# A change to a kernel

A Trainium2 kernel in Tile. Each change is traced through the code before it is run; then its result is given, and at the end why.

## The reference

~~~python
import jax, jax.numpy as jnp
from jax import lax
import numpy as np
D_MODEL = 1024
BATCH = 1
SEQ = 1024
DEPTH = 1
PLE_DIM = 256
HG_HEADS = 4
HG_DK = 128
HG_DV = 128
HG_KW = HG_HEADS * HG_DK
HG_VW = HG_HEADS * HG_DV
HG_CHUNK = 64
FOX_HEADS = 8
FOX_DH = 64
FOX_W = FOX_HEADS * FOX_DH
FOX_BLOCK = 128
D_FF = ((-(-8 * D_MODEL // 3) + 255) // 256) * 256
EPS = 1e-6
OFF_HG_Q = 0
OFF_HG_F = OFF_HG_Q + HG_KW
OFF_HG_I = OFF_HG_F + HG_KW
OFF_HG_G = OFF_HG_I + HG_VW
OFF_FOX_Q = OFF_HG_G + HG_VW
OFF_FOX_K = OFF_FOX_Q + FOX_W
OFF_FOX_V = OFF_FOX_K + FOX_W
OFF_FOX_F = OFF_FOX_V + FOX_W
OFF_GATE = OFF_FOX_F + FOX_HEADS
IN_COLS = OFF_GATE + 2 * D_MODEL
kernel_name = "hgrn2_fox_gated_hybrid"
def rms_norm(x, g):
    xf = x.astype(jnp.float32)
    y = xf * lax.rsqrt(jnp.mean(xf * xf, axis=-1, keepdims=True) + EPS)
    return (y * g.astype(jnp.float32)).astype(x.dtype)
def hgrn2_mixer(q, f_logit, i, g, lb, o_gain):
    B, S, _ = q.shape
    f32 = jnp.float32
    qf = jax.nn.silu(q.astype(f32))
    fg = lb + (1.0 - lb) * jax.nn.sigmoid(f_logit.astype(f32))
    kf = 1.0 - fg
    logf = jnp.log(fg)
    vf = i.astype(f32)
    n = S // HG_CHUNK
    def to_chunks(t, d):
        return t.reshape(B, n, HG_CHUNK, HG_HEADS, d).transpose(1, 0, 3, 2, 4)
    qc = to_chunks(qf, HG_DK)
    kc = to_chunks(kf, HG_DK)
    vc = to_chunks(vf, HG_DV)
    bc = jnp.cumsum(to_chunks(logf, HG_DK), axis=3)
    causal = jnp.tril(jnp.ones((HG_CHUNK, HG_CHUNK), dtype=bool))[:, :, None]
    def step(state, xs):
        qt, kt, vt, bt = xs
        inter = jnp.einsum('bhtc,bhcv->bhtv', qt * jnp.exp(bt), state)
        diff = bt[:, :, :, None, :] - bt[:, :, None, :, :]
        decay = jnp.exp(jnp.where(causal, diff, -jnp.inf))
        scores = jnp.einsum('bhtc,bhsc,bhtsc->bhts', qt, kt, decay)
        intra = jnp.einsum('bhts,bhsv->bhtv', scores, vt)
        b_last = bt[:, :, -1:, :]
        new_state = (jnp.exp(b_last[:, :, 0, :])[..., None] * state
                     + jnp.einsum('bhsc,bhsv->bhcv', kt * jnp.exp(b_last - bt), vt))
        return new_state, inter + intra
    s0 = jnp.zeros((B, HG_HEADS, HG_DK, HG_DV), f32)
    _, o = lax.scan(step, s0, (qc, kc, vc, bc))
    o = o.transpose(1, 0, 3, 2, 4).reshape(B, S, HG_HEADS, HG_DV)
    o = rms_norm(o, o_gain).reshape(B, S, HG_VW)
    o = o * jax.nn.silu(g.astype(f32))
    return o.astype(q.dtype)
def forgetting_attention(q, k, v, f_logit, f_bias, q_gain, k_gain):
    B, S, _ = q.shape
    f32 = jnp.float32
    def heads(t):
        return t.reshape(B, S, FOX_HEADS, FOX_DH).transpose(0, 2, 1, 3)
    qh = rms_norm(heads(q), q_gain).astype(f32)
    kh = rms_norm(heads(k), k_gain).astype(f32)
    vh = heads(v)
    logf = jax.nn.log_sigmoid(f_logit.astype(f32) + f_bias.astype(f32))
    c = jnp.cumsum(logf, axis=1).transpose(0, 2, 1)
    scale = FOX_DH ** -0.5
    outs = []
    for blk in range(S // FOX_BLOCK):
        t0 = blk * FOX_BLOCK
        t1 = t0 + FOX_BLOCK
        s = jnp.einsum('bhtd,bhsd->bhts', qh[:, :, t0:t1], kh[:, :, :t1]) * scale
        s = s + c[:, :, t0:t1, None] - c[:, :, None, :t1]
        mask = (t0 + jnp.arange(FOX_BLOCK))[:, None] >= jnp.arange(t1)[None, :]
        s = jnp.where(mask, s, -jnp.inf)
        pr = jax.nn.softmax(s, axis=-1).astype(vh.dtype)
        outs.append(jnp.einsum('bhts,bhsd->bhtd', pr, vh[:, :, :t1]))
    o = jnp.concatenate(outs, axis=2)
    return o.transpose(0, 2, 1, 3).reshape(B, S, FOX_W)
def setup_inputs(seed: int = 0) -> dict:
    key = jax.random.key(seed)
    ks = jax.random.split(key, 24)
    f32 = jnp.float32
    def w(k, shape, fan_in):
        return jax.random.normal(k, shape, f32) * (fan_in ** -0.5)
    def gain(k, shape):
        return 1.0 + 0.02 * jax.random.normal(k, shape, f32)
    return {
        "x": jax.random.normal(ks[0], (BATCH, SEQ, D_MODEL), f32),
        "p": jax.random.normal(ks[1], (DEPTH, BATCH, SEQ, PLE_DIM), f32),
        "norm_mix_g": gain(ks[2], (DEPTH, D_MODEL)),
        "w_in": w(ks[3], (DEPTH, D_MODEL, IN_COLS), D_MODEL),
        "hg_lb_logits": 0.1 * jax.random.normal(ks[4], (DEPTH + 1, HG_KW), f32),
        "hg_onorm_g": gain(ks[5], (DEPTH, HG_DV)),
        "fox_f_bias": jax.random.uniform(ks[6], (DEPTH, FOX_HEADS), f32, minval=1.0, maxval=4.0),
        "fox_q_norm_g": gain(ks[7], (DEPTH, FOX_DH)),
        "fox_k_norm_g": gain(ks[8], (DEPTH, FOX_DH)),
        "w_branch_a": w(ks[9], (DEPTH, HG_VW, D_MODEL), HG_VW),
        "w_branch_b": w(ks[10], (DEPTH, FOX_W, D_MODEL), FOX_W),
        "w_out": w(ks[11], (DEPTH, D_MODEL, D_MODEL), D_MODEL),
        "norm_ffn_g": gain(ks[12], (DEPTH, D_MODEL)),
        "w_ffn_gate": w(ks[13], (DEPTH, D_MODEL, D_FF), D_MODEL),
        "w_ffn_up": w(ks[14], (DEPTH, D_MODEL, D_FF), D_MODEL),
        "w_ffn_down": w(ks[15], (DEPTH, D_FF, D_MODEL), D_FF),
        "norm_ple_g": gain(ks[16], (DEPTH, D_MODEL)),
        "w_ple_gate": w(ks[17], (DEPTH, D_MODEL, D_MODEL), D_MODEL),
        "w_ple_proj": w(ks[18], (DEPTH, PLE_DIM, D_MODEL), PLE_DIM),
    }
def reference(x, p, norm_mix_g, w_in, hg_lb_logits, hg_onorm_g, fox_f_bias, fox_q_norm_g,
              fox_k_norm_g, w_branch_a, w_branch_b, w_out, norm_ffn_g, w_ffn_gate, w_ffn_up,
              w_ffn_down, norm_ple_g, w_ple_gate, w_ple_proj):
    lower_bounds = jnp.cumsum(jax.nn.softmax(hg_lb_logits.astype(jnp.float32), axis=0), axis=0)
    for layer in range(DEPTH):
        h = rms_norm(x, norm_mix_g[layer])
        z = h @ w_in[layer]
        y_a = hgrn2_mixer(z[..., OFF_HG_Q:OFF_HG_F], z[..., OFF_HG_F:OFF_HG_I],
                          z[..., OFF_HG_I:OFF_HG_G], z[..., OFF_HG_G:OFF_FOX_Q],
                          lower_bounds[layer], hg_onorm_g[layer])
        y_b = forgetting_attention(z[..., OFF_FOX_Q:OFF_FOX_K], z[..., OFF_FOX_K:OFF_FOX_V],
                                   z[..., OFF_FOX_V:OFF_FOX_F], z[..., OFF_FOX_F:OFF_GATE],
                                   fox_f_bias[layer], fox_q_norm_g[layer], fox_k_norm_g[layer])
        gate_a = jax.nn.sigmoid(z[..., OFF_GATE:OFF_GATE + D_MODEL])
        gate_b = jax.nn.sigmoid(z[..., OFF_GATE + D_MODEL:IN_COLS])
        merged = gate_a * (y_a @ w_branch_a[layer]) + gate_b * (y_b @ w_branch_b[layer])
        x = x + merged @ w_out[layer]
        hf = rms_norm(x, norm_ffn_g[layer])
        x = x + (jax.nn.silu(hf @ w_ffn_gate[layer]) * (hf @ w_ffn_up[layer])) @ w_ffn_down[layer]
        hp = rms_norm(x, norm_ple_g[layer])
        x = x + jax.nn.sigmoid(hp @ w_ple_gate[layer]) * (p[layer] @ w_ple_proj[layer])
    return x
_drawn_inputs = setup_inputs
def setup_inputs(seed=0):
    import zlib
    import numpy as np
    out = dict(_drawn_inputs(seed))
    spreads = {}
    factors = {'norm_mix_g': 5.052,
     'hg_lb_logits': 8.0,
     'hg_onorm_g': 7.57,
     'fox_q_norm_g': 8.0,
     'fox_k_norm_g': 8.0,
     'norm_ffn_g': 14.751,
     'norm_ple_g': 200.0,
     'w_ple_gate': 22.848,
     'p': 8.0,
     'w_ple_proj': 8.0}
    for name, (base, spread) in spreads.items():
        noise = np.random.default_rng([zlib.crc32(name.encode()), seed]).standard_normal(out[name].shape)
        drawn = base * np.exp(spread * noise) if base else spread * noise
        out[name] = __import__('jax').numpy.asarray(drawn.astype(out[name].dtype))
    for name, factor in factors.items():
        out[name] = (out[name] * factor).astype(out[name].dtype)
    return out
~~~

## The kernel

This version passes the check below. Parts that the changes do not touch are left out, as marked.

~~~python
import math
from contextlib import ExitStack
import numpy as np
import concourse.bass as bass
import concourse.tile as tile
from concourse import mybir
F32 = mybir.dt.float32
R = mybir.dt.float32r
U8 = mybir.dt.uint8
BF = mybir.dt.bfloat16
AF = mybir.ActivationFunctionType
ALU = mybir.AluOpType
AX = mybir.AxisListType
PSUM = bass.MemoryType.PSUM
DRAM = bass.MemoryType.DRAM
P = 128
T = 1024
D = 1024
KT = D // P
HALF = 512
D_FF = 2816
NFF = D_FF // P
NPAIR = NFF // 2
HG_HEADS = 4
PAIRS = 4
EPS = 1e-6
NEG = -1.0e30
WIDE = 17 * 64
PAD = 72
LEVELS = (64, 32, 16, 8, 4, 2, 1)
BIG = 2.0 ** 64
TINY = 2.0 ** -40
U_IN = 0
N_IN = 44
U_BR = U_IN + N_IN
U_OUT = U_BR + 8
U_GATE = U_OUT + 8
U_UP = U_GATE + NFF
U_DOWN = U_UP + NFF
U_PG = U_DOWN + NFF
U_PP = U_PG + 8
N_UNITS = U_PP + 2
C_ID, C_ONE, C_BLK, C_NH, C_SM = 0, 128, 129, 131, 163
S_MIX, S_FFN, S_PLE, S_LB, S_ON, S_GQ, S_GK, S_FB = 0, 8, 16, 24, 32, 33, 34, 35
N_SM = 43
GATES_BEFORE = ((7, 2), (18, 2), (22, 2))
NS = 6 + 2 + 3 + 1
NZ = 3
NW = 6
N_CONST = C_SM + N_SM
M_NAT, M_DIAG, M_TR, N_MASK = 896, 1024, 1280, 1408
def layer(ctx, tc, xT, pT, wts, wf_in, consts, masks, outT):
    nc = tc.nc
    dma = nc.sync.dma_start
    act = nc.scalar.activation
    tt = nc.vector.tensor_tensor
    stt = nc.vector.scalar_tensor_tensor
    ptt = nc.gpsimd.tensor_tensor
    pts = nc.gpsimd.tensor_scalar
    mm = nc.tensor.matmul
    const = ctx.enter_context(tc.tile_pool(name="const", bufs=1))
    const.tile([P, PAD], F32, name="pad")
    edge = ctx.enter_context(tc.tile_pool(name="edge", bufs=1, side="right"))
    edge.tile([P, 120], F32, name="edge")
    xpool = ctx.enter_context(tc.tile_pool(name="xpool", bufs=32))
    wpool = ctx.enter_context(tc.tile_pool(name="wpool", bufs=3))
    psum = ctx.enter_context(tc.tile_pool(name="psum", bufs=2, space=PSUM))
    dram = ctx.enter_context(tc.tile_pool(name="dram", bufs=1, space=DRAM))
    def bank(tag, bufs):
        return psum.tile([P, HALF], F32, tag=tag, bufs=bufs, name=f"ps_{tag}")
# ... lines 71 to 73 left out
    cf = const.tile([P, N_CONST], F32, name="cf")
# ... lines 75 to 81 left out
    def wide(tag, dt, bufs=None):
        return wpool.tile([P, WIDE], dt, tag=tag, bufs=bufs, name=tag)
    def fetch(u):
        if u not in raws:
            t = wide("raw", F32, 2)
            raws[u] = t[:, 0:D]
            if u in (16, 17):
                raws[u] = t[:, 0:4 * 264]
                v = raws[u].rearrange("p (k c) -> p k c", c=264)
                dma(v[:, :, 0:256], wts[u].rearrange("p (k c) -> p k c", c=256))
                dma(v[:, :, 256:264],
                    wf_in.rearrange("p (k c) -> p k c", c=8)[:, (u - 16) * 4:(u - 15) * 4])
            else:
                dma(raws[u], wts[u])
    def prep(u, pool=None, tag="w", bufs=None):
        if u in splits:
            return
        fetch(u)
        raw = raws.pop(u)
        if pool is None:
            hi, lo = [wide(t, R)[:, 0:raw.shape[1]] for t in ("whi", "wlo")]
        else:
            hi, lo = [pool.tile([P, D], R, tag=tag + t, name=t, bufs=bufs) for t in ("hi", "lo")]
        nc.scalar.copy(hi, raw)
        tt(lo, raw, hi.bitcast(F32), ALU.subtract)
        splits[u] = (hi, lo)
# ... lines 108 to 121 left out
    def weight(u, ahead=2):
        for i in range(pos[u], min(pos[u] + ahead + 1, len(order))):
            if (order[i] < U_GATE) == (u < U_GATE):
                prep(order[i])
        return splits.pop(u)
    def mm3(ps, w, x, k, first, last, more=False):
        mm(ps, w[0], x[0], start=first, stop=False, skip_group_check=more)
        mm(ps, w[0], x[1], start=False, stop=False, skip_group_check=more)
        mm(ps, w[1], x[0], start=False, stop=last, skip_group_check=more)
    def project(u, xs, banks):
        hi, lo = weight(u)
        for h in range(2):
            n = len(xs[h])
            for k in range(n):
                s = slice(k * P, (k + 1) * P)
                mm3(banks[h], (hi[:, s], lo[:, s]), xs[h][k], k, k == 0, k == n - 1)
    def split_scaled(src, gain, h):
        hi = xpool.tile([P, HALF], R, tag="x", name="xhi")
        lo = xpool.tile([P, HALF], R, tag="x", name="xlo")
        act(hi, src, AF.Copy if gain is None else AF.Identity,
            scale=1.0 if gain is None else gain)
        if gain is None:
            tt(lo, src, hi.bitcast(F32), ALU.subtract)
        else:
            stt(lo, src, gain, hi.bitcast(F32), ALU.mult, ALU.subtract)
        return hi, lo
    def broadcast_rows(r8, h, ps):
        for q in range(4):
            c = h * 4 + q
            nc.tensor.transpose(ps[:, q * P:(q + 1) * P],
                                r8[:, c:c + 1].broadcast_to([P, P]), ident)
    def rms_stats(acc, bank, tag="r8"):
        ps = bank()
        for b in range(8):
            mm(ps[:, b:b + 1], acc[:, b * P:(b + 1) * P], ones1, start=True, stop=True)
        nat = const.tile([P, 8], F32, tag="nat", name="nat")
        r8 = const.tile([P, 8], F32, tag=tag, name="r8")
        nc.vector.tensor_scalar(nat, ps[:, 0:8], 1.0 / D, EPS, ALU.mult, ALU.add)
        ptt(r8, nat, neghalf[:, 0:8], ALU.pow)
        return r8
    def rms_spread(r8, bank):
        rb = const.tile([P, T], F32, tag="rb", name="rb")
        for h in range(2):
            pr = bank()
            broadcast_rows(r8, h, pr)
            nc.scalar.copy(rb[:, h * HALF:(h + 1) * HALF], pr)
        return rb
    hv = lambda t, h: t[:, h * HALF:(h + 1) * HALF]
# ... lines 170 to 172 left out
    zpool = zstack.enter_context(tc.tile_pool(name="zpool", bufs=3, side="right"))
    dma(cf, consts)
    hstack = ExitStack()
    hg = hstack.enter_context(tc.tile_pool(name="hg", bufs=2, side="right"))
    page = lambda tag, bufs=None: hg.tile([P, T], F32, tag=tag, bufs=bufs, name=tag)
    w2 = lambda: hg.tile([P, HALF], F32, tag="w2", bufs=NW, name="w2")
    cm = hg.tile([P, 12 * P], U8, tag="cm", bufs=1, name="cm")
    def halves(t):
        return [hv(t, 0), hv(t, 1)]
    def skew(t, off, *dims):
        return bass.AP(t.tensor, t.offset + off, [list(t.ap[0])] + [list(d) for d in dims])
    hT = [[], []]
    hR = []
    acc = const.tile([P, T], F32, tag="rb", name="acc")
    def v_banks():
        return [zbank() for _ in range(3)] + [mbank() for _ in range(3)] + [abank() for _ in range(2)]
    def v_products(u, kk, k, banks, odd):
        hi, lo = splits[u]
        w = slice(kk * HALF, (kk + 1) * HALF)
# ... lines 192 to 202 left out
    raw = wide("raw", F32, 2)[:, 0:D]
    w0 = [wide(t, R)[:, 0:D] for t in ("whi", "wlo")]
    splits[order[0]] = w0
    for k in range(KT):
        xr = zpool.tile([P, T], F32, tag="z", name="xr") if k % 6 < 3 else page("w4", 3)
# ... lines 208 to 235 left out
    for c in range(8):
        t = w2() if c < 4 else hg.tile([P, HALF], F32, tag=("Kt", "Qt")[c % 2], name="vraw")
        (nc.scalar.copy if c % 2 else nc.vector.tensor_copy)(t, vb[c])
        vraw.append(t)
    mfa = zpool.tile([P, T], F32, tag="z", name="mfa")
    dma(mfa, masks[:, 0:T])
    mfb = zpool.tile([P, T], F32, tag="z", name="mfb")
# ... lines 243 to 245 left out
    identb = const.tile([P, P], BF, name="identb")
    nc.vector.tensor_copy(identb, ident)
    mnat = const.tile([P, P], BF, name="mnat")
    nc.vector.tensor_copy(mnat, mfa[:, M_NAT:M_NAT + P])
    mtr = const.tile([P, P], BF, name="mtr")
    nc.vector.tensor_copy(mtr, mfb[:, M_TR - T:M_TR - T + P])
    lb = const.tile([P, 4], F32, name="lb")
    oml = const.tile([P, 4], F32, name="oml")
    le = const.tile([P, 8], F32, name="le")
    lm = const.tile([P, 4], F32, name="lm")
# ... lines 256 to 264 left out
    gq8 = const.tile([P, 1], F32, name="gq8")
    nc.vector.tensor_scalar(gq8, sm[:, S_GQ:S_GQ + 1], 0.125, None, ALU.mult)
    def zproj(u, dst=None):
        hi, lo = weight(u)
        if dst is None:
            z = zpool.tile([P, T], F32, tag="z", name="z")
# ... lines 271 to 286 left out
    def defer(n, fn):
        deferred.append([n, fn])
    def run_deferred():
        for d in deferred:
            d[0] -= 1
        while deferred and deferred[0][0] <= 0:
            deferred.pop(0)[1]()
    def fill(n):
        debt[0] += n
        while debt[0] >= 1 and stream:
            debt[0] -= 1
            if next(stream[0], stream) is stream:
                stream.pop(0)
    def drain():
        debt[0] = 0.0
        while stream:
            fill(1)
        while deferred:
            deferred.pop(0)[1]()
        debt[0] = 0.0
    ya = dram.tile([HALF, T], F32, name="ya")
    yb = dram.tile([HALF, T], F32, name="yb")
    S = hg.tile([P, T], F32, tag="S", bufs=1, name="S")
# ... lines 310 to 313 left out
    def hg_project(h):
        Fp, Qp = page("F"), page("Q")
        yield from zproj(4 + h, halves(Fp))
        for i, _ in enumerate(zproj(h, halves(Qp))):
            if i == 2 * KT - 1:
                heads.append([Fp, Qp, page("b")])
            yield
# ... lines 321 to 342 left out
    def hg_project_gate(g):
        Gp = [page("G"), page("G")]
        gain.append([t.rearrange("p (c n d) -> p c n d", n=2, d=P) for t in Gp])
        for done in nproj(12 + 2 * g):
            for c, ps in done:
                act(Gp[c // 4][:, c % 4 * 256:c % 4 * 256 + 256], ps, AF.Identity,
                    scale=rx8[:, c:c + 1])
            yield
    def hg_decay(h, Fp, Qp, b):
        act(Fp, Fp, AF.Sigmoid)
        t = zpool.tile([P, T], F32, tag="z", name="t")
        act(t, Qp, AF.Sigmoid)
        nc.vector.tensor_scalar(Fp, Fp, oml[:, h:h + 1], lb[:, h:h + 1], ALU.mult, ALU.add)
        M = zpool.tile([P, T], F32, tag="z", name="M")
# ... lines 357 to 365 left out
        K = page("K", 1)
# ... lines 367 to 372 left out
    def hg_gain(Gp):
        for g in range(2):
            t = w2().rearrange("p (c d) -> p c d", d=P)
            act(t, Gp[g], AF.Sigmoid)
            tt(Gp[g], Gp[g], t, ALU.mult)
    tail = []
    def hg_mix(rate, h, K, bK, Fp, Qp, b):
        for li, hf in enumerate(LEVELS):
# ... lines 381 to 383 left out
            Kt = hg.tile([P, HALF], F32, tag="Kt", name="Kt")
            Qt = hg.tile([P, HALF], F32, tag="Qt", name="Qt")
# ... lines 386 to 433 left out
        E = page("w4", 3)
# ... lines 435 to 444 left out
        KH = hg.tile([P, 8, P], F32, tag="w4", bufs=3, name="KH")
# ... lines 446 to 453 left out
        el = const.tile([P, 8], F32, tag="el", name="el")
# ... lines 455 to 458 left out
        for g in range(2):
# ... lines 460 to 465 left out
            for q in range(n):
                c = g * 4 + q
                s = hg.tile([P, P], F32, tag="st", bufs=8, name="st")
# ... lines 469 to 473 left out
        nat = const.tile([P, 8], F32, tag="nat", name="nat")
        r8 = const.tile([P, 8], F32, tag="r8", name="r8")
# ... lines 476 to 494 left out
        def scale():
            Gp = [t[:, :, h % 2] for t in gain[h // 2]]
            if h + 1 < HG_HEADS:
                hg_gain(Gp)
            for g in range(2):
                yn.append(w2())
                for q in range(4):
                    c = g * 4 + q
                    qs = slice(q * P, (q + 1) * P)
                    stt(yn[g][:, qs], ob[g][:, qs], r8[:, c:c + 1], Gp[g][:, q], ALU.mult, ALU.mult)
        def finish():
            for g in range(2):
                ps = mbank()
                for q in range(4):
                    qs = slice(q * P, (q + 1) * P)
                    nc.tensor.transpose(ps[:, qs], yn[g][:, qs], ident)
                y = w2()
                act(y, ps, AF.Identity, scale=sm[:, S_ON:S_ON + 1])
                dma(ya[h * P:(h + 1) * P, g * HALF:(g + 1) * HALF], y)
# ... lines 514 to 522 left out
    qd = [dram.tile([PAIRS, P, T], F32, name="qd") for i in range(2)]
    crow = dram.tile([16, T], F32, name="crow")
    def fox_gates(fl):
        e = const.tile([P, 64], F32, name="fe")
# ... lines 527 to 547 left out
    def fox_project(g, i, half):
        gates = (g, i) == (0, 0)
        if gates:
            fl = const.tile([P, 64], F32, name="fl")
        for done in nproj(16 + 4 * i + 2 * g, 264 if gates else 256):
            for c, ps in done:
                if c % 4 == 0:
                    z = zpool.tile([P, T], F32, tag="z", name="zn")
# ... lines 556 to 562 left out
            if done and c % 4 == 3:
                ss = const.tile([P, 16], F32, tag="nat16", name="ss")
                r16 = const.tile([P, 16], F32, tag="r16", name="r16")
# ... lines 566 to 573 left out
                def store(c=c, z=z, r16=r16):
                    for h in range(2):
                        z3 = hv(z, h).rearrange("p (a d) -> p a d", d=64)
                        tt(z3, z3, r16[:, h * 8:h * 8 + 8].unsqueeze(2).broadcast_to([P, 8, 64]),
                           ALU.mult)
                    for n in range(2):
                        dma(qd[i][2 * g + n, :, c // 4 * HALF:c // 4 * HALF + HALF].rearrange(
                                "p (c d) -> p c d", d=P),
                            z.rearrange("p (c n d) -> p c n d", n=2, d=P)[:, :, n])
                defer(7, store)
            yield
    gd = dram.tile([NS * P, T], F32, name="gd")
    def gate_spill(n, pool):
        j, ab = gorder[n]
        t = [pool.tile([P, HALF], F32, tag="w2", bufs=NW if pool is hg else 4, name="gst") for h in range(2)]
        for i, _ in enumerate(zproj(28 + ab * 8 + j, t)):
            if i % KT == KT - 1:
                h = i // KT
                dma(gd[n * P:(n + 1) * P, h * HALF:(h + 1) * HALF], t[h])
            yield
    vhd = dram.tile([HG_HEADS, P, T], F32, name="vhd")
    vfd = dram.tile([2, PAIRS, P, T], F32, name="vfd")
    Fp, Qp = page("F"), page("Q")
    tiles = [(order[4], Fp), (order[5], Qp)]
    banks = []
    for i, (u, t) in enumerate(tiles):
        hi, lo = weight(u)
        for h in range(2):
# ... lines 602 to 608 left out
            if i == 0 and h == 1:
# ... lines 610 to 612 left out
                rr = const.tile([P, 8], F32, name="rr")
# ... lines 614 to 653 left out
    fstack = ExitStack()
    fx = fstack.enter_context(tc.tile_pool(name="fx", bufs=2, side="right", reuse_waits="tile"))
    f2 = lambda dt=F32: fx.tile([P, HALF], dt, tag="w2", bufs=4, name="w2")
    fb = lambda t: t.bitcast(F32)
    QA = [fx.tile([P, T], R, tag=f"QA{i}", bufs=1, name="QA") for i in range(2)]
    KA = [fx.tile([P, T], R, tag=f"KA{i}", bufs=1, name="KA") for i in range(2)]
    QB = [fx.tile([P, T], R, tag=f"QB{i}", bufs=1, name="QB") for i in range(2)]
    KB = [fx.tile([P, T], R, tag=f"KB{i}", bufs=1, name="KB") for i in range(2)]
    VH = fx.tile([P, 8 * 192], R, tag="VH", bufs=1, name="VH")
    VL = fx.tile([P, 8 * 192], R, tag="VL", bufs=1, name="VL")
# ... lines 664 to 668 left out
    staged = {}
    def fox_load(pr):
        for i in range(2):
            z = zpool.tile([P, T], F32, tag="z", name="zt")
            dma(z, qd[i][pr])
            staged[pr, i] = z
    def fox_norm(pr, i):
        z = staged[pr, i]
        hi = fx.tile([P, T], R, tag="stg", bufs=2, name="hi")
# ... lines 678 to 703 left out
    def fox_values(pr):
        for i, t in enumerate((VH, VL)):
            src = vfd[i, pr]
            f = fb(t)
            dma(f[:, 0:64], src[:, 0:64])
            dma(f[:, 1472:1536], src[:, 960:1024])
            dma(f[:, 128:1472].rearrange("p (n w) -> p n w", w=192)[:, :, 0:P],
                src[:, 64:960].rearrange("p (n w) -> p n w", w=P))
    def fox_mix(pr, steps, before):
# ... lines 713 to 715 left out
        u = const.tile([P, 16], F32, tag="u", name="u")
        u2 = const.tile([P, 8], F32, tag="u2", name="u2")
        for a in range(2):
            for b in range(8):
                tb = slice(b * P, (b + 1) * P)
                for g in range(1 if b < 4 else 2):
# ... lines 722 to 727 left out
                    if diag:
                        mm(ps[:, n - P:n], identb, mnat, start=False, stop=True)
                    dst = u[:, a * 8 + b:a * 8 + b + 1] if g == 0 else u2[:, a * 4 + b - 4:a * 4 + b - 3]
                    nc.vector.tensor_reduce(dst, ps[:, 0:n], axis=AX.X, op=ALU.max, negate=True)
                    if before:
                        before.pop(0)()
                    fill(0.6)
            tt(u[:, a * 8 + 4:a * 8 + 8], u[:, a * 8 + 4:a * 8 + 8], u2[:, a * 4:a * 4 + 4], ALU.min)
# ... lines 736 to 738 left out
        uh = fx.tile([16, P], R, tag="uh", bufs=1, name="uh")
        ul = fx.tile([16, P], R, tag="ul", bufs=1, name="ul")
# ... lines 741 to 746 left out
        LAG = 3
        HEAD = 0
        count = 0
        late = []
        for h in range(2):
# ... lines 752 to 754 left out
            def weigh():
                i, a, off, n, ph, pl = pend.pop(0)
                vs = slice(i * 192 + a * 64, i * 192 + a * 64 + P)
                mm(av[a][:, off:], VH[:, vs], ph[:, 0:n], start=i == 0, stop=False)
                mm(av[a][:, off:], VL[:, vs], ph[:, 0:n], start=False, stop=False)
                mm(av[a][:, off:], VH[:, vs], pl[:, 0:n], start=False, stop=i == nblk - 1)
            for i in range(nblk):
# ... lines 762 to 765 left out
                for a in range(2):
# ... lines 767 to 772 left out
                    p = fx.tile([P, HALF], F32, tag="p", bufs=2, name="p")
                    ph = fx.tile([P, HALF], R, tag="ph", bufs=3, name="ph")
                    pl = fx.tile([P, HALF], R, tag="pl", bufs=3, name="pl")
# ... lines 776 to 799 left out
            def divide(q, h=h, den=den, y=y):
                s = slice(q * P, (q + 1) * P)
                nc.vector.reciprocal(den[:, s], den[:, s])
                tt(y[:, s], y[:, s], den[:, s], ALU.mult)
                if q == 3:
                    dma(yb[pr * P:(pr + 1) * P, h * HALF:(h + 1) * HALF], y)
# ... lines 806 to 808 left out
    def gate_project(j, ab, pool):
        if pool is zpool:
            t = yield from zproj(28 + ab * 8 + j)
            gates[j, ab] = [hv(t, 0), hv(t, 1)]
        else:
            t = [pool.tile([P, HALF], F32, tag=f"g{h}", name="g") for h in range(2)]
            yield from zproj(28 + ab * 8 + j, t)
            gates[j, ab] = t
# ... lines 817 to 845 left out
    gp = gstack.enter_context(tc.tile_pool(name="gp", bufs=16, reuse_waits="tile"))
    tstack = ExitStack()
    tp = tstack.enter_context(tc.tile_pool(name="tp", bufs=2, side="right", reuse_waits="tile"))
    ys = {}
    def load_y(n):
        h, k = n // 8, n % 8
        t = tp.tile([P, HALF], F32, tag="y", bufs=NY, name="y")
        dma(t, (ya if k < 4 else yb)[k % 4 * P:(k % 4 + 1) * P, h * HALF:(h + 1) * HALF])
        ys[n] = t
    NY = 6
# ... lines 856 to 866 left out
    def load_gates(j):
        for n in range(2 * j, min(2 * j + 2, NS)):
            t = [gp.tile([P, HALF], F32, tag=f"g{h}", name="g") for h in range(2)]
            for h in range(2):
                dma(t[h], gd[n * P:(n + 1) * P, h * HALF:(h + 1) * HALF])
            gates[gorder[n]] = t
# ... lines 873 to 875 left out
    for j in range(8):
        hi, lo = weight(U_BR + j)
        load_gates(j + 2)
        for h in range(2):
# ... lines 880 to 888 left out
            t1 = tp.tile([P, HALF], F32, tag="t1", name="t1")
            t2 = tp.tile([P, HALF], F32, tag="t2", name="t2")
# ... lines 891 to 893 left out
            mh = gp.tile([P, HALF], R, tag=f"g{h}", name="mh")
            ml = gp.tile([P, HALF], R, tag=f"g{h}", name="ml")
# ... lines 896 to 900 left out
    x1d = dram.tile([D, T], F32, name="x1d")
    qstack = ExitStack()
    xq = qstack.enter_context(tc.tile_pool(name="xq", bufs=10, side="right", reuse_waits="tile"))
    ostack = ExitStack()
    op = ostack.enter_context(tc.tile_pool(name="op", bufs=3, side="right", reuse_waits="tile"))
    slots = []
    def xslot():
        n = len(slots)
        if n < 32:
            t = xpool.tile([P, HALF], R, tag="x", name="xo")
        elif n < 42:
            t = xq.tile([P, HALF], R, tag="x", name="xo")
        else:
            t = xb.tile([P, HALF], R, tag="x", name="xo")
        slots.append(t)
        return t
    def split_to(src, gain, hi, lo):
        if gain is None:
            nc.scalar.copy(hi, src)
            tt(lo, src, hi.bitcast(F32), ALU.subtract)
        else:
            act(hi, src, AF.Identity, scale=gain)
            stt(lo, src, gain, hi.bitcast(F32), ALU.mult, ALU.subtract)
        return hi, lo
    fB = {n: [None] * 4 for n in ("b11", "b21", "b22", "t1", "t2", "t3", "t4")}
    w5 = lambda: op.tile([P, HALF], F32, tag="w5", bufs=3, name="w5")
    def out_project(j):
        t = op.tile([P, T], F32, tag="x1", bufs=3, name="x1")
        dma(t, xT[j * P:(j + 1) * P, :])
        banks = [zbank(), zbank()]
# ... lines 931 to 940 left out
        return t
    def operand(n, k, src, gain):
        fB[n][k] = split_to(src, gain, xslot(), xslot())
    def operands_upper(k, xa):
        ga = sm[:, S_FFN + k:S_FFN + k + 1]
        operand("b11", k, hv(xa, 0), ga)
        d = w5()
        tt(d, hv(xa, 1), hv(xa, 0), ALU.subtract)
        operand("t1", k, d, ga)
        nc.vector.tensor_scalar(d, d, ga, None, ALU.mult)
        return d
    def operands_lower(k, xa, xc, d):
        ga = sm[:, S_FFN + k:S_FFN + k + 1]
        gc = sm[:, S_FFN + k + 4:S_FFN + k + 5]
        operand("b21", k, hv(xc, 0), gc)
        operand("b22", k, hv(xc, 1), gc)
        stt(d, hv(xc, 1), gc, d, ALU.mult, ALU.subtract)
        operand("t2", k, d, None)
        e = w5()
        nc.vector.tensor_scalar(e, hv(xa, 1), ga, None, ALU.mult)
        stt(e, hv(xc, 1), gc, e, ALU.mult, ALU.subtract)
        operand("t3", k, e, None)
        stt(d, hv(xc, 0), gc, d, ALU.mult, ALU.subtract)
        operand("t4", k, d, None)
    acc = const.tile([P, T], F32, tag="rb", name="acc")
# ... lines 966 to 974 left out
    xb = bstack.enter_context(tc.tile_pool(name="xb", bufs=14, reuse_waits="tile"))
    d = operands_upper(3, xa)
    order_pe = tc.manual_schedule(engines={mybir.EngineType.PE})
    order_pe.__enter__()
    astack = ExitStack()
    ap = astack.enter_context(tc.tile_pool(name="ap", bufs=2, reuse_waits="tile"))
    sd = dram.tile([NPAIR, P, 4 * HALF], F32, name="sd")
    hb = dram.tile([7, NPAIR, P, HALF], F32, name="hb")
    B11, B21, B22, T1, T2, T3, T4 = range(7)
    S2, S3, S4, S1 = range(4)
    w6 = lambda: bp.tile([P, HALF], F32, tag="w6", name="w6")
    def down_sums(kp, q):
        t = bp.tile([P, 4, 256], F32, tag="sw", bufs=1, name="sw")
        for i in range(2):
            src = wts[U_DOWN + 2 * kp + i].rearrange("p (b c) -> p b c", b=2)
            dma(t[:, 2 * i:2 * i + 2, :], src[:, :, q * 256:(q + 1) * 256])
        ptt(t[:, 3], t[:, 1], t[:, 3], ALU.add)
        ptt(t[:, 1], t[:, 0], t[:, 1], ALU.subtract)
        ptt(t[:, 0], t[:, 3], t[:, 0], ALU.subtract)
        ptt(t[:, 2], t[:, 2], t[:, 0], ALU.subtract)
        dst = sd[kp].rearrange("p (b c) -> p b c", b=4)
        dma(dst[:, :, q * 256:(q + 1) * 256], t)
    def store_hidden(kp, even, b21, b22):
        b11, b12, t1 = even
        dma(hb[B21, kp], b21)
        dma(hb[B22, kp], b22)
        ptt(b12, b22, b12, ALU.subtract)
        dma(hb[T3, kp], b12)
        t2 = w6()
        ptt(t2, b22, t1, ALU.subtract)
        dma(hb[T2, kp], t2)
        t4 = w6()
        ptt(t4, b21, t2, ALU.subtract)
        dma(hb[T4, kp], t4)
    w7 = lambda: ap.tile([P, HALF], F32, tag="w7", bufs=4, name="w7")
    def ffn_weights(f):
        rp = wpool if f % 2 == 0 else ap
        rg = rp.tile([P, D], F32, tag="raw", bufs=2, name="rg")
        dma(rg, wts[U_GATE + f])
        ru = rp.tile([P, D], F32, tag="raw", bufs=2, name="ru")
        dma(ru, wts[U_UP + f])
        g = split_to(rg, None, wide("whi", R)[:, 0:D],
                     wide("wlo", R)[:, 0:D])
        u = split_to(hv(ru, 1), None, hv(wide("whi", R)[:, 0:D], 0),
                     hv(wide("wlo", R)[:, 0:D], 0))
        ptt(hv(ru, 1), hv(ru, 0), hv(ru, 1), ALU.add)
        ptt(hv(ru, 0), hv(rg, 0), hv(ru, 0), ALU.subtract)
        tt(hv(rg, 0), hv(ru, 1), hv(rg, 0), ALU.subtract)
        tt(hv(rg, 1), hv(rg, 1), hv(rg, 0), ALU.subtract)
        a = split_to(ru, None, ap.tile([P, D], R, tag="shi", name="sahi"),
                     ap.tile([P, D], R, tag="slo", name="salo"))
        b = split_to(rg, None, ap.tile([P, D], R, tag="shi", name="sbhi"),
                     ap.tile([P, D], R, tag="slo", name="sblo"))
        return {"a11": (g, 0), "a12": (g, 1), "a22": (u, 0), "s3": (a, 0), "s1": (a, 1),
                "s2": (b, 0), "s4": (b, 1)}
    def block(n, w, x):
        (hi, lo), half = w
        ps = (zbank, mbank)[n % 2]()
        for k in range(4):
            s = slice(half * HALF + k * P, half * HALF + (k + 1) * P)
            mm3(ps, (hi[:, s], lo[:, s]), x[k], k, k == 0, k == 3)
        return ps
    wnext = ffn_weights(0)
    operands_lower(3, xa, xc, d)
    ostack.close()
    bp = astack.enter_context(tc.tile_pool(name="bp", bufs=9, reuse_waits="tile"))
    for f in range(NFF):
        w = wnext
        p1, p5 = w7(), w7()
        nc.scalar.copy(p1, block(f, w["a11"], fB["b11"]))
        q5 = block(f + 1, w["s1"], fB["t1"])
        nc.scalar.copy(p5, q5)
        c11, u2, u4 = w6(), w6(), w6()
# ... lines 1048 to 1051 left out
        if f == 0:
            rb = rms_spread(r8, abank)
        tt(u4, q5, u2, ALU.add)
        tt(c11, c11, hv(rb, 0), ALU.mult)
        if f + 1 < NFF:
            wnext = ffn_weights(f + 1)
        tt(u4, block(f, w["s4"], fB["b22"]), u4, ALU.add)
        tt(u4, u4, hv(rb, 1), ALU.mult)
        tt(u2, block(f + 1, w["s3"], fB["t3"]), u2, ALU.add)
        ptt(p5, u2, p5, ALU.add)
        for s, h in ((c11, 0), (u4, 1)):
            act(s, s, AF.Silu)
            ptt(s, s, hv(rb, h), ALU.mult)
        tt(u2, block(f, w["a22"], fB["t4"]), u2, ALU.add)
        tt(c11, c11, u2, ALU.mult)
        tt(u4, u4, p5, ALU.mult)
        down_sums(f // 2, f % 2)
        if f % 2 == 0:
            dma(hb[B11, f // 2], c11)
            t1 = w6()
            ptt(t1, u4, c11, ALU.subtract)
            dma(hb[T1, f // 2], t1)
            even = (c11, u4, t1)
        else:
            store_hidden(f // 2, even, c11, u4)
    astack.close()
    bstack.close()
    qstack.close()
    x1p = ctx.enter_context(tc.tile_pool(name="x1p", bufs=8, side="right", reuse_waits="tile"))
    dq = ctx.enter_context(tc.tile_pool(name="dq", bufs=4, reuse_waits="tile"))
    dp = ctx.enter_context(tc.tile_pool(name="dp", bufs=4, reuse_waits="tile"))
    hp = [[None] * KT, [None] * KT]
    x1 = []
    acc = const.tile([P, T], F32, tag="rb", name="acc")
    started = set()
    def residual_norm(j, h, t):
        hp[h][j] = split_scaled(t, sm[:, S_PLE + j:S_PLE + j + 1], h)
        if h not in started:
            started.add(h)
            act(hv(acc, h), t, AF.Square)
        else:
            sq = dp.tile([P, HALF], F32, tag="o", bufs=4, name="sq")
            act(sq, t, AF.Square)
            ptt(hv(acc, h), hv(acc, h), sq, ALU.add)
    lower = lambda kp, i, half: wts[U_DOWN + 2 * kp + i][:, half * HALF:(half + 1) * HALF]
    summed = lambda kp, i: sd[kp][:, i * HALF:(i + 1) * HALF]
    products = [
        (lambda kp: lower(kp, 0, 0), B11, 0, True, [(0, 1), (1, 0), (1, 1)], []),
        (lambda kp: summed(kp, S2), T2, 1, True, [(0, 1)], []),
        (lambda kp: lower(kp, 1, 0), B21, 0, False, [(0, 0)], [(0, 0)]),
        (lambda kp: summed(kp, S3), T3, 1, False, [(1, 1)], []),
        (lambda kp: summed(kp, S1), T1, 0, True, [(1, 1)], [(1, 1)]),
        (lambda kp: lower(kp, 1, 1), T4, 1, False, [(1, 0)], [(1, 0)]),
        (lambda kp: summed(kp, S4), B22, 0, False, [(0, 1)], [(0, 1)]),
    ]
    todo = [(p, kp) for p in range(7) for kp in range(NPAIR)]
    def down_operands(p, kp):
        raw = dp.tile([P, D], F32, tag="dr", name="dr")
        dma(hv(raw, 0), products[p][0](kp))
        dma(hv(raw, 1), hb[products[p][1], kp])
        return split_to(raw, None, wide("whi", R)[:, 0:D], wide("wlo", R)[:, 0:D])
    pT2 = [[], []]
    wp = []
    def ple_operands():
        for k in range(2):
            t = wide("raw", F32, 2)[:, 0:D]
            dma(t, pT[k * P:(k + 1) * P, :])
            for h in range(2):
                pT2[h].append(split_to(hv(t, h), None,
                                       dq.tile([P, HALF], R, tag="ph", name="ph"),
                                       dq.tile([P, HALF], R, tag="pl", name="pl")))
            prep(U_PP + k, dq, "pp", 2)
            wp.append(splits.pop(U_PP + k))
    ready = [down_operands(*todo[i]) for i in range(2)]
    second = [abank(), abank(), mbank(), mbank()]
    banks = [[zbank(), zbank(), zbank(), mbank()], second]
    for n, (p, kp) in enumerate(todo):
        hi, lo = ready.pop(0)
        if n + 2 < len(todo):
            ready.append(down_operands(*todo[n + 2]))
        elif n + 2 == len(todo):
            prep(U_PG)
        if n == 3:
            for j in range(8):
                t = x1p.tile([P, T], F32, tag="x1", name="x1")
                dma(t, x1d[j * P:(j + 1) * P, :])
                x1.append(t)
        if n == 4 * NPAIR:
            ple_operands()
        if n == 6 * NPAIR:
            fetch(U_PG)
            fetch(U_PG + 1)
        _, _, g, begin, into, done = products[p]
        for jj in range(4):
            s = slice(jj * P, (jj + 1) * P)
            mm3(banks[g][jj], (hi[:, s], lo[:, s]), (hv(hi, 1), hv(lo, 1)), kp, begin and kp == 0,
                kp == NPAIR - 1, not begin)
        if kp == NPAIR - 1:
            for fh, th in into:
                for jj in range(4):
                    t = hv(x1[fh * 4 + jj], th)
                    tt(t, banks[g][jj], t, ALU.add)
            for fh, th in done:
                for jj in range(4):
                    residual_norm(fh * 4 + jj, th, hv(x1[fh * 4 + jj], th))
    def ple_project(j):
        bp = [(mbank, abank)[j % 2 ^ 1]() for h in range(2)]
        s = slice(j * P, (j + 1) * P)
        for h in range(2):
            for k in range(2):
                mm3(bp[h], (wp[k][0][:, s], wp[k][1][:, s]), pT2[h][k], k, k == 0, k == 1)
        return bp
    def gate_products(w, bank, h, ks=range(KT)):
        for i, k in enumerate(ks):
            s = slice(k * P, (k + 1) * P)
            mm3(bank, (w[0][:, s], w[1][:, s]), hp[h][k], k, i == 0, i == KT - 1)
    def ple_finish(j, bg, bp):
        for h in range(2):
            t = dp.tile([P, HALF], F32, tag="o", bufs=4, name="o")
            tt(t, bg[h], hv(rb, h), ALU.mult)
            act(t, t, AF.Sigmoid)
            tt(t, bp[h], t, ALU.mult)
            tt(t, t, hv(x1[j], h), ALU.add)
            dma(outT[j * P:(j + 1) * P, h * HALF:(h + 1) * HALF], t)
    bps = [ple_project(0)]
# ... lines 1177 to 1193 left out
def _tiles(w):
    k, n = w.shape
    return w.reshape(k // P, P, n // P, P).transpose(2, 1, 0, 3).reshape(n // P, P, k)
# ... lines 1197 to 1213 left out
def kernel(**inputs):
# ... lines 1215 to 1249 left out
    args = [nc.dram_tensor(k, v.shape, mybir.dt.from_np(v.dtype), kind="ExternalInput").ap()
            for k, v in arrays.items()]
    args.append(nc.dram_tensor("outT", (D, T), F32, kind="ExternalOutput").ap())
# ... lines 1253 to 1257 left out
~~~

## The check

Each version is built for the chip and then run in the instruction-level simulator with its race detector on. The run must end, and the outputs must be finite and agree with the reference within bounds. A version can fail by a data race, a semaphore race, a deadlock, NaN or inf, wrong values, a read of memory that it has not written, or a refusal by the build. The simulator fills memory that was never written with NaN and refuses most reads of bytes that still belong to an earlier tile. Tile gives a tile its slot at its first write; tiles of one tag take their slots in the order in which the code first writes them, while other ready work may be reordered; a deadlock over slots is found when the kernel is built. The race detector takes semaphore waits and drains, with what follows from them, as order. Queue order serves between TensorE's matmuls and transposes, except in the row-tile case below; on another engine it does not order a compute instruction's write after an earlier compute instruction's read, whatever the distance. It also counts as data races, when nothing orders them, two engines on one PSUM bank and 32-partition quadrant, reads included; two matmuls from different row tiles of one tiling mode into one bank and quadrant; and two Pool instructions in which different Q7 cores both read or both write the same 16 partitions, the cores being counted from each operand's start partition. A wait on an engine's compute instruction covers its earlier compute instructions. Most reads of SBUF or PSUM bytes last written under another tensor's name are refused, padding included.

## Change 1, to the kernel above

~~~diff
--- before.py
+++ after.py
@@ -666,6 +666,29 @@
         nc.gpsimd.memset(fb(KA[i][64:96, :]), 1.0)
     nc.gpsimd.memset(fb(VH).rearrange("p (n w) -> p n w", w=192)[:, :, 64:128], 1.0)
     nc.gpsimd.memset(fb(VL).rearrange("p (n w) -> p n w", w=192)[:, :, 64:128], 0.0)
+    sd = dram.tile([4, NPAIR, P, HALF], F32, name="sd")
+    wsum = fstack.enter_context(tc.tile_pool(name="wsum", bufs=6, reuse_waits="tile"))
+    S2, S3, S4, S1 = range(4)
+    def down_sums():
+        for kp in range(NPAIR):
+            t = {}
+            for n, (i, b) in (("21", (0, 1)), ("22", (1, 1)), ("11", (0, 0)), ("12", (1, 0))):
+                t[n] = wsum.tile([P, HALF], F32, tag="sw", name="sw")
+                dma(t[n], wts[U_DOWN + 2 * kp + i][:, b * HALF:(b + 1) * HALF])
+            yield
+            ptt(t["22"], t["21"], t["22"], ALU.add)
+            yield
+            ptt(t["21"], t["11"], t["21"], ALU.subtract)
+            dma(sd[S1, kp], t["22"])
+            yield
+            ptt(t["11"], t["22"], t["11"], ALU.subtract)
+            dma(sd[S3, kp], t["21"])
+            yield
+            ptt(t["12"], t["12"], t["11"], ALU.subtract)
+            dma(sd[S2, kp], t["11"])
+            yield
+            dma(sd[S4, kp], t["12"])
+    wsums = down_sums()
     staged = {}
     def fox_load(pr):
         for i in range(2):
@@ -731,6 +754,7 @@
                     nc.vector.tensor_reduce(dst, ps[:, 0:n], axis=AX.X, op=ALU.max, negate=True)
                     if before:
                         before.pop(0)()
+                    next(wsums, None)
                     fill(0.6)
             tt(u[:, a * 8 + 4:a * 8 + 8], u[:, a * 8 + 4:a * 8 + 8], u2[:, a * 4:a * 4 + 4], ALU.min)
         fill(5)
@@ -978,34 +1002,53 @@
     order_pe.__enter__()
     astack = ExitStack()
     ap = astack.enter_context(tc.tile_pool(name="ap", bufs=2, reuse_waits="tile"))
-    sd = dram.tile([NPAIR, P, 4 * HALF], F32, name="sd")
     hb = dram.tile([7, NPAIR, P, HALF], F32, name="hb")
     B11, B21, B22, T1, T2, T3, T4 = range(7)
-    S2, S3, S4, S1 = range(4)
     w6 = lambda: bp.tile([P, HALF], F32, tag="w6", name="w6")
-    def down_sums(kp, q):
-        t = bp.tile([P, 4, 256], F32, tag="sw", bufs=1, name="sw")
-        for i in range(2):
-            src = wts[U_DOWN + 2 * kp + i].rearrange("p (b c) -> p b c", b=2)
-            dma(t[:, 2 * i:2 * i + 2, :], src[:, :, q * 256:(q + 1) * 256])
-        ptt(t[:, 3], t[:, 1], t[:, 3], ALU.add)
-        ptt(t[:, 1], t[:, 0], t[:, 1], ALU.subtract)
-        ptt(t[:, 0], t[:, 3], t[:, 0], ALU.subtract)
-        ptt(t[:, 2], t[:, 2], t[:, 0], ALU.subtract)
-        dst = sd[kp].rearrange("p (b c) -> p b c", b=4)
-        dma(dst[:, :, q * 256:(q + 1) * 256], t)
-    def store_hidden(kp, even, b21, b22):
-        b11, b12, t1 = even
-        dma(hb[B21, kp], b21)
-        dma(hb[B22, kp], b22)
-        ptt(b12, b22, b12, ALU.subtract)
-        dma(hb[T3, kp], b12)
-        t2 = w6()
-        ptt(t2, b22, t1, ALU.subtract)
-        dma(hb[T2, kp], t2)
-        t4 = w6()
-        ptt(t4, b21, t2, ALU.subtract)
-        dma(hb[T4, kp], t4)
+    stores = []
+    def hidden_sums(f, upper, lower):
+        kp = f // 2
+        if f % 2 == 0:
+            t1 = w6()
+            ptt(t1, lower, upper, ALU.subtract)
+            even[:] = [lower, t1]
+            stores.extend([(hb[B11, kp], upper), (hb[T1, kp], t1)])
+        else:
+            b12, t1 = even
+            t2, t4 = w6(), w6()
+            ptt(b12, lower, b12, ALU.subtract)
+            ptt(t2, lower, t1, ALU.subtract)
+            ptt(t4, upper, t2, ALU.subtract)
+            stores.extend([(hb[B21, kp], upper), (hb[B22, kp], lower), (hb[T3, kp], b12),
+                           (hb[T2, kp], t2), (hb[T4, kp], t4)])
+    def store_hidden():
+        while stores:
+            dma(*stores.pop(0))
+    block_of = lambda kp, i, half: wts[U_DOWN + 2 * kp + i][:, half * HALF:(half + 1) * HALF]
+    summed = lambda kp, i: sd[i, kp]
+    products = [
+        (lambda kp: block_of(kp, 0, 0), B11, 0, True, [(0, 1), (1, 0), (1, 1)], []),
+        (lambda kp: summed(kp, S2), T2, 1, True, [(0, 1)], []),
+        (lambda kp: block_of(kp, 1, 0), B21, 0, False, [(0, 0)], [(0, 0)]),
+        (lambda kp: summed(kp, S3), T3, 1, False, [(1, 1)], []),
+        (lambda kp: summed(kp, S1), T1, 0, True, [(1, 1)], [(1, 1)]),
+        (lambda kp: block_of(kp, 1, 1), T4, 1, False, [(1, 0)], [(1, 0)]),
+        (lambda kp: summed(kp, S4), B22, 0, False, [(0, 1)], [(0, 1)]),
+    ]
+    todo = [(p, kp) for p in range(7) for kp in range(NPAIR)]
+    loaded = []
+    ready = []
+    def down_load(n):
+        p, kp = todo[n]
+        raw = (wide("raw", F32, 2)[:, 0:D] if n < 2 else
+               dp.tile([P, D], F32, tag="dr", name="dr"))
+        dma(hv(raw, 0), products[p][0](kp))
+        dma(hv(raw, 1), hb[products[p][1], kp])
+        loaded.append(raw)
+    def down_split():
+        ready.append(split_to(loaded.pop(0), None, wide("whi", R)[:, 0:D],
+                              wide("wlo", R)[:, 0:D]))
+    even = []
     w7 = lambda: ap.tile([P, HALF], F32, tag="w7", bufs=4, name="w7")
     def ffn_weights(f):
         rp = wpool if f % 2 == 0 else ap
@@ -1037,7 +1080,8 @@
     wnext = ffn_weights(0)
     operands_lower(3, xa, xc, d)
     ostack.close()
-    bp = astack.enter_context(tc.tile_pool(name="bp", bufs=9, reuse_waits="tile"))
+    sstack = ExitStack()
+    bp = sstack.enter_context(tc.tile_pool(name="bp", bufs=11, side="right", reuse_waits="tile"))
     for f in range(NFF):
         w = wnext
         p1, p5 = w7(), w7()
@@ -1055,6 +1099,11 @@
         tt(c11, c11, hv(rb, 0), ALU.mult)
         if f + 1 < NFF:
             wnext = ffn_weights(f + 1)
+        else:
+            down_load(0)
+            down_load(1)
+            down_split()
+        store_hidden()
         tt(u4, block(f, w["s4"], fB["b22"]), u4, ALU.add)
         tt(u4, u4, hv(rb, 1), ALU.mult)
         tt(u2, block(f + 1, w["s3"], fB["t3"]), u2, ALU.add)
@@ -1065,23 +1114,17 @@
         tt(u2, block(f, w["a22"], fB["t4"]), u2, ALU.add)
         tt(c11, c11, u2, ALU.mult)
         tt(u4, u4, p5, ALU.mult)
-        down_sums(f // 2, f % 2)
-        if f % 2 == 0:
-            dma(hb[B11, f // 2], c11)
-            t1 = w6()
-            ptt(t1, u4, c11, ALU.subtract)
-            dma(hb[T1, f // 2], t1)
-            even = (c11, u4, t1)
-        else:
-            store_hidden(f // 2, even, c11, u4)
+        if f + 1 == NFF:
+            down_split()
+        hidden_sums(f, c11, u4)
     astack.close()
     bstack.close()
-    qstack.close()
-    x1p = ctx.enter_context(tc.tile_pool(name="x1p", bufs=8, side="right", reuse_waits="tile"))
     dq = ctx.enter_context(tc.tile_pool(name="dq", bufs=4, reuse_waits="tile"))
     dp = ctx.enter_context(tc.tile_pool(name="dp", bufs=4, reuse_waits="tile"))
+    out_tile = lambda: dp.tile([P, HALF], F32, tag="o", name="o")
+    out_tile()
+    dp.tile([P, D], F32, tag="pad", bufs=1, name="pad")
     hp = [[None] * KT, [None] * KT]
-    x1 = []
     acc = const.tile([P, T], F32, tag="rb", name="acc")
     started = set()
     def residual_norm(j, h, t):
@@ -1090,26 +1133,9 @@
             started.add(h)
             act(hv(acc, h), t, AF.Square)
         else:
-            sq = dp.tile([P, HALF], F32, tag="o", bufs=4, name="sq")
+            sq = out_tile()
             act(sq, t, AF.Square)
             ptt(hv(acc, h), hv(acc, h), sq, ALU.add)
-    lower = lambda kp, i, half: wts[U_DOWN + 2 * kp + i][:, half * HALF:(half + 1) * HALF]
-    summed = lambda kp, i: sd[kp][:, i * HALF:(i + 1) * HALF]
-    products = [
-        (lambda kp: lower(kp, 0, 0), B11, 0, True, [(0, 1), (1, 0), (1, 1)], []),
-        (lambda kp: summed(kp, S2), T2, 1, True, [(0, 1)], []),
-        (lambda kp: lower(kp, 1, 0), B21, 0, False, [(0, 0)], [(0, 0)]),
-        (lambda kp: summed(kp, S3), T3, 1, False, [(1, 1)], []),
-        (lambda kp: summed(kp, S1), T1, 0, True, [(1, 1)], [(1, 1)]),
-        (lambda kp: lower(kp, 1, 1), T4, 1, False, [(1, 0)], [(1, 0)]),
-        (lambda kp: summed(kp, S4), B22, 0, False, [(0, 1)], [(0, 1)]),
-    ]
-    todo = [(p, kp) for p in range(7) for kp in range(NPAIR)]
-    def down_operands(p, kp):
-        raw = dp.tile([P, D], F32, tag="dr", name="dr")
-        dma(hv(raw, 0), products[p][0](kp))
-        dma(hv(raw, 1), hb[products[p][1], kp])
-        return split_to(raw, None, wide("whi", R)[:, 0:D], wide("wlo", R)[:, 0:D])
     pT2 = [[], []]
     wp = []
     def ple_operands():
@@ -1122,20 +1148,34 @@
                                        dq.tile([P, HALF], R, tag="pl", name="pl")))
             prep(U_PP + k, dq, "pp", 2)
             wp.append(splits.pop(U_PP + k))
-    ready = [down_operands(*todo[i]) for i in range(2)]
+    down_load(2)
+    down_load(3)
+    x1 = [None] * KT
+    xorder = [jj + 4 * b for jj in range(4) for b in range(2)]
+    lazy = []
+    def add_bank(j, h, bank):
+        t = hv(x1[j], h)
+        tt(t, bank, t, ALU.add)
     second = [abank(), abank(), mbank(), mbank()]
     banks = [[zbank(), zbank(), zbank(), mbank()], second]
     for n, (p, kp) in enumerate(todo):
         hi, lo = ready.pop(0)
+        if n + 4 < len(todo):
+            down_load(n + 4)
         if n + 2 < len(todo):
-            ready.append(down_operands(*todo[n + 2]))
+            down_split()
         elif n + 2 == len(todo):
             prep(U_PG)
-        if n == 3:
-            for j in range(8):
-                t = x1p.tile([P, T], F32, tag="x1", name="x1")
-                dma(t, x1d[j * P:(j + 1) * P, :])
-                x1.append(t)
+        if n == 2:
+            store_hidden()
+            sstack.close()
+            qstack.close()
+            x1p = ctx.enter_context(tc.tile_pool(name="x1p", bufs=8, side="right",
+                                                 reuse_waits="tile"))
+        if 2 <= n <= 16 and n % 2 == 0:
+            j = xorder.pop(0)
+            x1[j] = x1p.tile([P, T], F32, tag="x1", name="x1")
+            dma(x1[j], x1d[j * P:(j + 1) * P, :])
         if n == 4 * NPAIR:
             ple_operands()
         if n == 6 * NPAIR:
@@ -1147,13 +1187,16 @@
             mm3(banks[g][jj], (hi[:, s], lo[:, s]), (hv(hi, 1), hv(lo, 1)), kp, begin and kp == 0,
                 kp == NPAIR - 1, not begin)
         if kp == NPAIR - 1:
-            for fh, th in into:
-                for jj in range(4):
-                    t = hv(x1[fh * 4 + jj], th)
-                    tt(t, banks[g][jj], t, ALU.add)
+            for jj in range(4):
+                for fh, th in into:
+                    lazy.append(lambda j=fh * 4 + jj, th=th, b=banks[g][jj]: add_bank(j, th, b))
             for fh, th in done:
                 for jj in range(4):
-                    residual_norm(fh * 4 + jj, th, hv(x1[fh * 4 + jj], th))
+                    lazy.append(lambda j=fh * 4 + jj, th=th: residual_norm(j, th, hv(x1[j], th)))
+        if lazy:
+            lazy.pop(0)()
+    while lazy:
+        lazy.pop(0)()
     def ple_project(j):
         bp = [(mbank, abank)[j % 2 ^ 1]() for h in range(2)]
         s = slice(j * P, (j + 1) * P)
@@ -1167,7 +1210,7 @@
             mm3(bank, (w[0][:, s], w[1][:, s]), hp[h][k], k, i == 0, i == KT - 1)
     def ple_finish(j, bg, bp):
         for h in range(2):
-            t = dp.tile([P, HALF], F32, tag="o", bufs=4, name="o")
+            t = out_tile()
             tt(t, bg[h], hv(rb, h), ALU.mult)
             act(t, t, AF.Sigmoid)
             tt(t, bp[h], t, ALU.mult)
~~~

### Trace

1. The diff in order:
   - Fox setup: a DRAM tile `sd` of [4, 11, P, 512], pool `wsum` (tag `sw`, 6 slots of 2 KiB, left side) on `fstack`, and the generator `down_sums`.
   - `fox_mix`: one `next(wsums, None)` per trip.
   - FFN prologue: the old `sd` and `down_sums` go. `hidden_sums`, the list `stores`, `products`, `todo`, `down_load` and `down_split` arrive.
   - `bp` moves to the right side in `sstack`, with 11 slots and no `sw` tag.
   - FFN loop: the stores of f-1 are issued in f. At f=21, two down loads and two splits are added.
   - Tail: `dq` and `dp` (with `o`, a pad and `dr`) open while `bp` and `xq` still live. `x1p` opens at n=2. x1 loads fall on even n from 2 to 16. Loads run four ahead and splits two ahead. Bank additions go through `lazy`.
   - `ple_finish` takes `out_tile()`.

2. Values in `down_sums`. The old t0..t3 are blocks (0,0), (0,1), (1,0), (1,1), stored at indices S2=0, S3=1, S4=2, S1=3. The new names are "11"=t0, "21"=t1, "12"=t2, "22"=t3. "22"=21+22 goes to S1, "21"=11-21 to S3, "11"=22-11 to S2 and "12"=12-11 to S4. These match the old operations and order. Each store is traced after its final write and before that slot's next tile.

3. Does the generator finish? A `fox_mix` call makes 2*(4*1+4*2)=24 trips. The generator has 11*4=44 yields, so the 45th `next` issues the last S4 store. Two calls give 48 and `PAIRS`=4 gives 96. The call site is left out, but each of the four pairs of `yb` needs a call. All of `sd` is written long before p=1 reads it.

4. Slots of `sw`. For kp=0, tiles 0-3. For kp=1, tiles 4 and 5 are fresh, and 6 and 7 take the slots of 0 and 1, whose add, subtract and stores are already traced. S4 of kp is traced before the loads of kp+1, because the generator runs through to the next yield. No cycle. The Pool operands are all SBUF, fp32 and start at partition 0, which is legal. The hardware's lack of order between Q7 cores matters little here, since a Pool instruction's core k touches the same 16 partitions each time.

5. Is there room in the fox phase? Visible bytes:
   - xpool 65536, wpool 8*4352=34816, zpool 12288.
   - fx: QA/KA/QB/KB 32768, VH/VL 12288, w2 8192, stg 8192, uh/ul 1024, p 4096, ph/pl 12288, together 78848.
   - That makes 191488; with wsum's 12288 it is 203776, besides const and edge.

   The old FFN phase fits with xpool 65536, wpool 34816, xb 28672, ap 32768, bp 18432+4096 and xq 20480, which is 204800 besides const and edge. The fox phase is 1024 bytes below a sum that builds. An unprinted fx tag could spoil this, but printed lines show none.

6. Room in the other phases. New FFN: bp 11*2048=22528 equals the old 18432+4096, so 204800 again. Early tail: xpool 65536, wpool 34816, dq (ph 8192, pl 8192, pp 16384) 32768, dp (dr 16384, o 8192, pad 4096) 28672, bp 22528, xq 20480, which is 204800 exactly. After n=2, x1p's 32768 replaces 43008.

7. Pool nesting. Right side: edge, xq, then bp after `ostack.close()`. `sstack` closes before `qstack`, so it is last in, first out. Left side: ap above xb, closed in that order, and then dq and dp. `wsum` lies above wpool. gp (65536) could not coexist with fx for space, so fstack is closed before gp.

8. Slots of `w6`. A pair of trips takes c, u2, u4, t1 (0-3) and c, u2, u4, t2, t4 (4-8). Next even trip: 9 and 10 are fresh. 11 needs a released slot; that of 0, whose B11 store was traced in the odd trip, comes free. So does that of 1, for 12. For the following odd trip the slot of 2 comes free too, the T3 source, stored in the even trip just before. The slots of 4, 5 and 6 come free as well, all stored or dead. While a new even trip allocates three, five await stores: 8 of 11. No slot waits on a store traced later.

9. Values in `hidden_sums`. Even: t1=u4-c11. Odd: b12=b22-b12, t2=b22-t1, t4=b21-t2, with upper=b21 and lower=b22, as before. `even[:]` fills the list made below the function and before the loop. The stores queued at f=21 are issued by `store_hidden()` at n=2, before bp closes. Load 10 (B11, kp=10) comes at n=6, after its store in f=21. Load 11+10=21 (T2, kp=10) comes at n=17.

10. Early operands at f=21. `raw` in wpool was last used by f=20 weights, already split. The `whi` sequence is g20, u20, g21, u21, d0, d1. d0 takes u20's slot, last read by `a22` in f=20. d1 takes g21's slot. Its split stands after every block of f=21, so all readers of g21 are traced. The first `down_load` calls use n=0 and 1, so `dp` is untouched until it exists.

11. Main loop rotation. At n=0, load 4 and split 2 take place; d2 takes u21's slot. In general d(n+2) takes d(n-1), consumed a trip earlier, and load n+4 takes raw n, split at n-2. At n=40: load 44, split 42. At n=72 the last load is 76, and at n=74 the last split is 76. Loads are 77 and splits 2+75=77.

12. Do the lazy additions read the banks in time?
    - At n=10, 12 items enter; one is popped per trip, so the last goes at n=21. Group 0 is accumulated further by p=2 from n=22, just in time.
    - At n=21 four more enter, popped at 22-25; p=3 writes group 1 from 33.
    - At n=32 eight enter, popped at 32-39; additions end at 35, and p=4 restarts group 0 at 44.
    - At n=43: 43-46, with p=5 from 55. At n=54: additions 54-57, with p=6 from 66. At n=65: additions 65-68, norms to 72. At n=76 one is popped and the `while` empties seven.

    The reads precede each overwrite in trace order, and the tracker orders two engines on one bank. No stale or double sum.

13. Is each x1 present when added? Loads: 0 at n=2, 4 at 4, 1 at 6, 5 at 8, 2 at 10, 6 at 12, 3 at 14, 7 at 16. Additions: j=0 at 10, 4 at 11, 1 at 13, 5 at 14, 2 at 16, 6 at 17, 3 at 19, 7 at 20. All are loaded first. The lambdas bind j, th and the bank as defaults.

14. Norms follow the additions of their own quarter. They take 16*2=32 xpool tiles, the whole pool, after the FFN operands have gone. `acc` is first written per half by `Square`, as `started` ensures. The unwritten `out_tile()` and pad are never read and take no slot by a first write.

15. Weighing. No certain fault is found. The riskiest new access is the group 0 bank read deferred to n=21, closed by one `lazy.pop(0)()` per trip against p=2's start at n=22. The remaining doubt is space in the fox phase under left-out tags, and the pads. The forecast is a pass.

Verdict before the run: it passes the check (chance of passing: 83 in 100).

### Result

The version passed the check. It also gave the right result on a Trainium2 chip.

## Why change 1 passed

A near version gave wrong values:

~~~text
output 0 (1, 1024, 1024): relative error 8.535e-01 (under 2e-2 is asked for); farthest at (0, 551, 526): 422.6684875488281 for -387.9134216308594
~~~

From that version to this one:

~~~diff
--- before.py
+++ after.py
@@ -673,5 +673,5 @@
         for kp in range(NPAIR):
             t = {}
-            for n, (i, b) in (("21", (1, 0)), ("22", (1, 1)), ("11", (0, 0)), ("12", (0, 1))):
+            for n, (i, b) in (("21", (0, 1)), ("22", (1, 1)), ("11", (0, 0)), ("12", (1, 0))):
                 t[n] = wsum.tile([P, HALF], F32, tag="sw", name="sw")
                 dma(t[n], wts[U_DOWN + 2 * kp + i][:, b * HALF:(b + 1) * HALF])
~~~

The change rewrites `down_sums` under new names, and its easiest slip is which block each name gets. The old code filled `t[:, 2 * i:2 * i + 2, :]`, so slots 0 to 3 held blocks (i, b) = (0,0), (0,1), (1,0), (1,1). The new table keeps this: `("21", (0, 1))` is old slot 1 and `("12", (1, 0))` old slot 2. S1 is (0,1)+(1,1), S3 is (0,0)-(0,1), S2 is S1-(0,0) and S4 is (1,0)-S2, as before.

The near version differs only by exchanging those two pairs. S1 becomes (1,0)+(1,1), and S3, S2 and S4 change with it. Four of the seven `products` then use wrong weights, while the three `block_of` operands stay right. The values remain finite and every access ordered, which fits the message: relative error 8.535e-01 and no race or NaN. The deciding rule comes from the code: the seven products combine correctly only with these four sums.

The other tight place is `lazy`. Group 0's twelve additions enter at n=10 and the one `lazy.pop(0)()` per trip takes the last at n=21. The matmuls of p=2 write those banks again from n=22.

The trace in hindsight. The forecast was right. Step 2 decided the near version's point: it mapped all four names to old slots and matched the signs. Step 12 closed the bank timing. Step 3 is false in "The generator has 11*4=44 yields, so the 45th `next`": the body has five yields, so 55, and the 56th `next` issues the last S4 store. Two calls (48 trips) are thus too few, three give 72 and four give 96, so its conclusion stands. Step 5's space doubt, and step 3's use of the unprinted call site, rested on left-out lines. The pass settles that the build finds room and that the sums arrive in time on this build.

To carry over. When block sums of a weight are rewritten under new names, map each name to its old (tile, column half) index and expand every stored sum in the original blocks, since a swap leaves shapes, ordering and finiteness intact.
